# A change to a kernel

A Trainium2 kernel in raw Bass. Each change is traced through the code before it is run; then its result is given, and at the end why.

## The inputs

From the reference program:

~~~python
D_MODEL = 1024
BATCH = 1
SEQ = 1024
DEPTH = 2
DEC_BATCH = 8
DEC_SEQ = 4
PAST_LEN = 8192
PAGE_SIZE = 128
N_MIXERS = 2
BRANCH = D_MODEL
HEAD_DIM = 128
N_HEADS = BRANCH // HEAD_DIM
HEAD_DK = HEAD_DIM
HEAD_DV = HEAD_DIM
CONV_W = 3
HGRN_CHUNK = 64
N_CONV_LAYERS = (DEPTH + 1) // 2
N_HGRN_LAYERS = DEPTH // 2
RMS_EPS = 1e-6
LOG_F_FLOOR = -20.0
kernel_name = "hybrid_shortconv_hgrn2_decode_step"
_drawn_inputs = setup_inputs
def setup_inputs(seed: int = 0) -> dict:
    key = jax.random.key(seed)
    ks = jax.random.split(key, 11)
    E = BRANCH
    return {
        "x_prompt": jax.random.normal(ks[0], (BATCH, SEQ, D_MODEL), jnp.float32),
        "x_sample": jax.random.normal(ks[1], (DEC_BATCH, DEC_SEQ, D_MODEL), jnp.float32),
        "state_conv": jax.random.normal(ks[2], (N_CONV_LAYERS, DEC_BATCH, CONV_W - 1, E), jnp.float32),
        "state_hgrn": 0.5 * jax.random.normal(ks[3], (N_HGRN_LAYERS, DEC_BATCH, N_HEADS, HEAD_DK, HEAD_DV), jnp.float32),
        "norm_pre": 1.0 + 0.05 * jax.random.normal(ks[4], (DEPTH, D_MODEL), jnp.float32),
        "w_in": jax.random.normal(ks[5], (DEPTH, D_MODEL, 4 * E), jnp.float32) * D_MODEL ** -0.5,
        "conv_w": jax.random.normal(ks[6], (N_CONV_LAYERS, CONV_W, E), jnp.float32) * CONV_W ** -0.5,
        "hgrn_lb_logits": 0.5 * jax.random.normal(ks[7], (N_HGRN_LAYERS, E), jnp.float32),
        "hgrn_onorm": 1.0 + 0.05 * jax.random.normal(ks[8], (N_HGRN_LAYERS, HEAD_DV), jnp.float32),
        "w_out": jax.random.normal(ks[9], (DEPTH, E, D_MODEL), jnp.float32) * E ** -0.5,
        "norm_post": 1.0 + 0.05 * jax.random.normal(ks[10], (DEPTH, D_MODEL), jnp.float32),
    }
def setup_inputs(seed=0):
    import zlib
    import numpy as np
    out = dict(_drawn_inputs(seed))
    spreads = {}
    factors = {}
    for name, (base, spread) in spreads.items():
        noise = np.random.default_rng([zlib.crc32(name.encode()), seed]).standard_normal(out[name].shape)
        drawn = base * np.exp(spread * noise) if base else spread * noise
        out[name] = __import__('jax').numpy.asarray(drawn.astype(out[name].dtype))
    for name, factor in factors.items():
        out[name] = (out[name] * factor).astype(out[name].dtype)
    return out
~~~

## The kernel

This version passes the check below. Parts that the changes do not touch are left out, as marked.

~~~python
from contextlib import ExitStack
import concourse.bass as bass
from concourse import mybir
F32 = mybir.dt.float32
F32R = mybir.dt.float32r
U8 = mybir.dt.uint8
ALU = mybir.AluOpType
ACT = mybir.ActivationFunctionType
AX = mybir.AxisListType
P = 128
D = 1024
KT = D // P
NP = 1024
NB, NS = 8, 4
NSAMP = NB * NS
T = NP + NSAMP
CH = T // 3
NCH = 3
# ... lines 19 to 21 left out
QSCALE = float(P) ** -0.5
# ... lines 23 to 27 left out
HT, QT = T // 2, T // 4
NQ = 4
KH = KT // 2
PRODUCTS = ("m1", "m2", "m6", "m7", "m5", "m4", "m3")
ORDER2 = (4, 0, 5, 1, 6, 2, 8, 3, 7)
PARTS = 4
class Events:
    def __init__(self, sem, names):
        self.sem, self.names = sem, list(names)
        self.index = {n: k for k, n in enumerate(self.names)}
        self.cursor = 0
    def now(self, name):
        assert self.names[self.cursor % len(self.names)] == name, (name, self.names[self.cursor % len(self.names)])
        self.cursor += 1
        return self.sem
    def at(self, round_, name):
        return round_ * len(self.names) + self.index[name] + 1
def build(nc, x_prompt, x_sample, state_conv, state_hgrn, norm_pre, w_in, conv_w, lb_logits, onorm,
          w_out, norm_post, y_prompt, y_sample, conv_p, conv_s, hgrn_p, hgrn_s):
    ctx = ExitStack()
    with ctx:
        def sb(name, shape, dt=F32):
            return ctx.enter_context(nc.sbuf_tensor(name, shape, dt))
        def sem(name):
            return ctx.enter_context(nc.semaphore(name))
        REG = 2 * KT * T
        SLOT = 2 * KH * HT
# ... lines 55 to 59 left out
        arena = sb("arena", [P, ARENA])
# ... lines 61 to 69 left out
        B_OP = {"m1": operand(reg_a, 0), "m2": operand(reg_a, 1), "m6": operand(reg_a, 2), "m7": operand(reg_a, 3),
                "m5": operand(reg_b, 0), "m4": operand(reg_b, 1), "m3": operand(reg_b, 2)}
        o_raw = nc.alloc_sbuf_tensor_at("o_raw", [P, KT * T], F32, offset=reg_b_at + 4 * 3 * SLOT)
        h_raw = o_raw[:, :].rearrange("p (k t) -> p k t", k=KT)
# ... lines 74 to 107 left out
        c_acc = pl.take(T)
        c_m1 = pl.take(HT)
        c_gate = pl.take(T)
# ... lines 111 to 132 left out
        r_K = pl.take(T)
        r_Q, r_f, r_q, r_kr, r_vr, r_g = [pl.take(T) for _ in range(6)]
# ... lines 135 to 137 left out
        r_tt = sb("r_tt", [P, T // 2])
# ... lines 139 to 148 left out
        r_sq = r_Q
# ... lines 150 to 153 left out
        o_t = rows_at(5 * D + 224 + T)
        o_g = rows_at(8 * T + 64)
        o_tr = [rows_at(8 * T + 64 + (1 + i) * D) for i in range(2)]
        assert 8 * T + 64 + 3 * D <= ARENA
        def o_part(i, half):
            rows = (wraw[:, 0].rearrange("p k c -> p (k c)"), wraw[:, 1].rearrange("p k c -> p (k c)"), r_q, r_vr)[i]
            return rows[:, half * HALF:(half + 1) * HALF]
        bank = [ctx.enter_context(nc.psum_tensor(f"bank{i}", [P, 512], F32)) for i in range(8)]
        x1_dram = nc.dram_tensor("x1_scratch", (T, D), F32, kind="Internal").ap()
# ... lines 163 to 167 left out
        bank_free = [sem(f"bank_free{i}") for i in range(4)]
        pool_ev = Events(sem("pool_ev"), ["id0", "id"] + [f"m{m}{s}" for m in MASKED for s in "abc"]
                         + [f"b{g}{s}" for g in range(3) for s in "abc"] + ["d0", "d1", "d2", "qb0"])
        S_AN = Events(sem("start_act_norm"), ["sq", "sd"])
        S_AT = Events(sem("start_act_split"), ["hi"])
        S_DN = Events(sem("start_dve_norm"), ["rs", "xn"])
        S_DT = Events(sem("start_dve_split"), ["ta", "tb"])
        S_LO = Events(sem("start_dve_lo"), ["lo"])
        T_DVE = Events(sem("sums_dve"), ["t1", "t3", "l5", "l7", "t2", "t4", "l6", "l4"])
        T_ACT = Events(sem("sums_act"), ["h5", "h7", "h6", "h4"])
# ... lines 178 to 184 stand in the diff
        M_PE = Events(sem("block_product"), [f"{m}{q}" for m in PRODUCTS for q in range(2)])
        C_ACT = Events(sem("conv_act"), [f"{s}{side}{q}" for side in "ab" for s in ("m1", "u2", "m7") for q in range(2)]
                       + ["g1", "g0"])
# ... lines 188 to 194 stand in the diff
        A_PO = Events(sem("out_act"), ["s0", "s1", "sd1", "sq", "sd2"])
        V_PO = Events(sem("out_dve"), ["ms", "rs", "t0", "t1", "x1", "rs2", "xn"])
        P_TR = Events(sem("turn_pe"), ["ta", "tb"])
        V_TR = Events(sem("turn_dve"), ["ga", "gb", "lo"])
        A_TR = Events(sem("turn_act"), ["hi"])
# ... lines 200 to 206 stand in the diff
                                     "vl", "vs", "am", "as", "w2", "u2", "qb", "k3c", "kl", "w4", "c4", "u4", "w8", "c8", "u8", "w16", "c16", "u16", "w32", "c32", "u32", "ss",
                                     "sn0", "snew", "w64", "c64", "u64"]
                    + [f"s{c}" for c in range(CK)] + ["r0", "r1", "rs", "rss", "on0", "on1", "ons"])
        AR = Events(sem("rec_act"), ["vh", "vt", "kts", "os", "sqs", "kt", "sq0", "sq1", "sd", "sds"])
# ... lines 211 to 218 left out
        NW2, NW3 = NW1 + KT, NW1 + 5 * KT
        LOADED = 2 * (KT - 1)
        G_IN2 = 4 * NQ
        G_OUT2 = G_IN2 + 4 * KT * NCH
        LASTP = 2 * (KT - 1) - 1
        J0_BANK = (0, 1, 2, 7)
        X_BANKS = ((6, 7), (0, 1))
        Y_BANKS, Z_BANKS = (2, 3), (4, 5)
        def wsrc(w, col):
            return w[:, bass.ds(col, P)].rearrange("(k p) c -> p k c", p=P)
        def emptied(n):
            return n + 1
        def bank_use(n):
            return n - KT
# ... lines 233 to 239 left out
        def _(sp):
            def load_w(n, src, slot, half, guard=True):
                if guard:
                    sp.wait_ge(w_lo, n - 1)
                sp.dma_start(wraw[:, slot], src).then_inc(w_in_s[slot], 16)
            def load_input(i):
                r = rows_of(i)
                src = x_prompt[0, i * P:(i + 1) * P, :] if i < 8 else x_sample.rearrange("b s d -> (b s) d")
                sp.dma_start(st_x[i % 3][0:r, :], src).then_inc(x_in[i % 3], 16)
            load_input(0)
            for src, row, n in ((norm_pre, PRE, 2), (norm_post, POST, 2), (conv_w[0], CW, 3), (lb_logits, LBL, 1)):
                sp.dma_start(st_vec[row:row + n * KT, :], src.rearrange("l (k p) -> (l k) p", p=P)).then_inc(vec_in, 16)
# ... lines 252 to 264 left out
            def load_pair(n, side, first=False):
                p = 2 * n + side
                for slot, t in ((0, 1 + 2 * side), (1, 2 * side)):
                    src = wsrc(w_in[0], n * P + (P + COL0[t]))
# ... lines 269 to 272 left out
                    sp.dma_start(wraw[:, slot], src).then_inc(w_in_s[slot], 16)
# ... lines 274 to 313 left out
            load_w(NW3 - 1, wsrc(w_in[1], ZC + (KT - 1) * P), 1, None)
            for k in range(KT):
                load_w(NW3 + k, wrows(w_out[1], k), k % 2, None)
# ... lines 317 to 340 left out
        def _(pool):
# ... lines 342 to 356 left out
            for g in range(3):
                own = bmask[g * NSAMP:(g + 1) * NSAMP, :]
                pool.memset(own, 1.0).then_inc(pool_ev.now(f"b{g}a"), 1)
# ... lines 360 to 385 left out
        def _(pe):
# ... lines 387 to 390 left out
            for k in range(KT):
                mm = nc.tensor.transpose(bank[6][:, k * 16:(k + 1) * 16], st_row[0:16, k * P:(k + 1) * P],
                                         ident[0:16, 0:16])
                if k < NQ:
                    mm.then_inc(bank_free[k], 1)
# ... lines 396 to 409 left out
            def group(b, w, src, c, use, mid=None):
                pe.wait_ge(bank_free[b], emptied(use))
# ... lines 412 to 421 left out
            def first_group(g):
                t, q = (g % 2, g // 2) if g < 2 * NQ else (g // NQ, g % NQ)
                b = J0_BANK[g % 4]
                pe.wait_ge(bank_free[g % 4], emptied(g // 4))
# ... lines 426 to 428 left out
                cols = slice(q % 2 * QT, (q % 2 + 1) * QT)
                for k in range(KT):
                    src = B_OP[(("m1", "m4"), ("m2", "m3"))[k // KH][q // 2]]
# ... lines 432 to 454 left out
            def pair_products(j, side, first=False):
# ... lines 456 to 458 left out
                def x_free(q):
                    if not first:
                        if side == 0:
                            pe.wait_ge(C_DVE.sem, C_DVE.at(j - 2, f"u1{q}"))
                        else:
                            pe.wait_ge(O_DVE.sem, O_DVE.at(j - 2, f"acc1{q}"))
                    elif side == 0:
                        pe.wait_ge(bank_free[3], emptied(NQ))
                    else:
                        pe.wait_ge(bank_free[q], emptied(NQ))
                def y_free(q):
# ... lines 470 to 473 left out
                    else:
                        pe.wait_ge(bank_free[2], emptied(NQ))
# ... lines 476 to 484 left out
                block_product(p, "m6", X, False, lambda q: pe.wait_ge(C_ACT.sem, C_ACT.at(j - 1, f"m1{s}{q}")))
                block_product(p, "m7", Z_BANKS, True, z_free)
                block_product(p, "m5", X, False, lambda q: pe.wait_ge(C_ACT.sem, C_ACT.at(j - 1, f"u2{s}{q}")))
                if first and side == 0:
                    pe.wait_ge(T_DVE.sem, T_DVE.at(0, "l4"))
                block_product(p, "m4", Z_BANKS, False, lambda q: pe.wait_ge(C_ACT.sem, C_ACT.at(j - 1, f"m7{s}{q}")))
# ... lines 491 to 525 left out
            def first_rows(i):
                if i == 0:
                    for q in range(2):
                        pe.wait_ge(O_DVE.sem, O_DVE.at(KT - 2, f"acc1{q}"))
# ... lines 530 to 580 left out
            def rec(h, s, last):
# ... lines 582 to 584 left out
                elif s == 1:
                    for c in range(NCH):
                        pe.wait_ge(bank_free[c], emptied(bank_use(NW2) + 2 + 4 * h))
# ... lines 588 to 663 left out
            def iteration(j, last):
                base = NW2 - 1 + 4 * j
                for t in range(4):
                    runs = list(tile(base + t, (1 + t) % 2, bank_use(base + t)))
                    for c in range(NCH):
# ... lines 669 to 673 left out
            def part(n, ks):
                if ks[0] == 0:
                    if n >= NCH:
                        pe.wait_ge(part_moved, n - 2)
                    else:
                        pe.wait_ge(bank_free[n], emptied(bank_use(NW3)))
# ... lines 680 to 683 left out
            def first_parts(*ks):
                for k in ks:
                    pe.wait_ge(w_lo, NW3 + k + 1)
                    if k == 0:
                        pe.wait_ge(o_lo, KT - 1)
                    for n in range(NCH):
# ... lines 690 to 693 left out
            runs = list(tile(NW3 - 1, 1, bank_use(NW3 - 1)))
# ... lines 695 to 708 left out
            for n, i in enumerate(ORDER2):
# ... lines 710 to 713 left out
                elif n == 1:
# ... lines 715 to 718 left out
                if n == 0:
                    pe.wait_ge(o_lo, KT)
                    pe.wait_ge(w_lo, NW3 + KT)
                products(KT - 1, where, wout_tile(reg_a, KT - 1), o1, i, i < PARTS, True).then_inc(y_done, 1)
        @block.scalar
        def _(act):
            A = nc.scalar.activation
            def split_hi(s, half, used, dst=None):
                act.wait_ge(w_in_s[s], (half + LOADED) * 16)
                act.wait_ge(proj_done, used)
                A(wsplit[:, s, 0] if dst is None else dst, wraw[:, s], ACT.Copy).then_inc(w_hi, 1)
            def normalise(i):
# ... lines 731 to 734 left out
                A(reg_b[0:r, 0:D], st_x[i % 3][0:r, :], ACT.Square,
                  accum_out=small[0:r, i:i + 1]).then_inc(S_AN.now("sq"), 1)
                act.wait_ge(S_AN.sem, S_AN.at(i, "sq"))
                A(small[0:r, 16 + i:17 + i], small[0:r, i:i + 1], ACT.Sqrt, bias=eps[0:r, :],
                  scale=1.0 / D).then_inc(S_AN.now("sd"), 1)
            def first_hi(t):
                act.wait_ge(w_in_s[t % 2], 16 * (t // 2 + 1))
                if t >= 2:
                    act.wait_ge(proj_done, 2 * NQ - 1 + t % 2)
                A(wsplit[:, t % 2, 0], wraw[:, t % 2], ACT.Copy).then_inc(w_hi, 1)
            def token_hi(q):
                act.wait_ge(S_DT.sem, S_DT.at((2, 4, 6, 8)[q], "tb"))
                for kk in range(2):
                    ins = A(B_OP[(("m1", "m4"), ("m2", "m3"))[kk][q // 2]][0][:, :, q % 2 * QT:(q % 2 + 1) * QT],
                            h_raw[:, kk * KH:(kk + 1) * KH, q * QT:(q + 1) * QT], ACT.Copy)
                ins.then_inc(S_AT.now("hi"), 1)
            us = c_u[:, UL:].rearrange("p (b s) -> p b s", b=NB)
            def first_v(q):
                act.wait_ge(proj_done, 2 * q + 1)
                b = (0, 2)[q % 2]
                a, e = q * QT, min((q + 1) * QT, NP)
                ins = A(c_u[:, 2 + a:2 + e], bank[b][:, 0:e - a], ACT.Copy)
                if q == NQ - 1:
                    ins = A(us[:, :, 2:], bank[b][:, e - a:QT].rearrange("p (b s) -> p b s", b=NB), ACT.Copy)
                ins.then_inc(bank_free[b], 1)
            act.wait_ge(eps_set, 1)
            A(small[:, 47:48], eps[:, :], ACT.Sqrt)
# ... lines 762 to 777 left out
            A(st_lb[:, 1], st_lb[:, 0], ACT.Exp).then_inc(K_ACT, 1)
            first_v(2)
            first_v(3)
            def sums_hi(name, event, dst):
                act.wait_ge(T_DVE.sem, T_DVE.at(0, event))
                kk, tt = {"t1": (0, 0), "t3": (0, 1), "t2": (1, 1), "t4": (1, 0)}[event]
                if event == "t4":
                    act.wait_ge(proj_done, 4 * NQ)
                A(B_OP[dst][0], h_raw[:, kk * KH:(kk + 1) * KH, tt * HT:(tt + 1) * HT],
                  ACT.Copy).then_inc(T_ACT.now(name), 1)
            def block_hi(p, name, first=False):
                if name == "m1":
                    act.wait_ge(w_in_s[1], 16 * p + 48)
                elif name == "m4":
                    act.wait_ge(w_in_s[0], 16 * p + 48)
                elif name in ("m6", "m7", "m5", "m3"):
# ... lines 794 to 796 left out
                elif name in ("m1", "m2"):
                    act.wait_ge(proj_done, 3 * NQ)
                elif name in ("m6", "m7"):
                    act.wait_ge(proj_done, 4 * NQ)
                A(w_block(name)[0], A_RAW[name], ACT.Copy).then_inc(W_HI.now(name), 1)
            first_hi(2)
            sums_hi("h5", "t1", "m5")
            sums_hi("h7", "t3", "m7")
            first_hi(3)
            sums_hi("h6", "t2", "m6")
            for name in ("m1", "m2"):
                block_hi(0, name, True)
# ... lines 809 to 815 stand in the diff
            def move(j, what, s, banks, product, dst, guard):
                p = 2 * j - 2 + "ab".index(s)
                for q in range(2):
                    act.wait_ge(M_PE.sem, M_PE.at(p, f"{product}{q}"))
                    if q == 0 and guard is not None:
                        guard()
                    A(dst[:, q * QT:(q + 1) * QT], bank[banks[q]][:, 0:QT], ACT.Copy).then_inc(C_ACT.now(f"{what}{s}{q}"), 1)
            def conv_pair(j, side, first=False, last=False):
# ... lines 824 to 826 left out
                following = not (last and side)
                m1_free = u2_free = m7_free = None
                if side:
                    m1_free = lambda: act.wait_ge(C_DVE.sem, C_DVE.at(j - 1, "c11a1"))
                    u2_free = lambda: act.wait_ge(C_DVE.sem, C_DVE.at(j - 1, "u0"))
# ... lines 832 to 838 stand in the diff
                    block_hi(p + 1, "m1")
                    block_hi(p + 1, "m2")
                else:
                    out_hi(0)
                    for k in range(4):
                        conv_o_hi(k)
                move(j, "u2", s, X, "m6", c_gate[:, 0:HT], u2_free)
# ... lines 846 to 850 left out
                move(j, "m7", s, Z_BANKS, "m7", c_gate[:, HT:], m7_free)
                if following:
                    block_hi(p + 1, "m7")
                    block_hi(p + 1, "m5")
                else:
                    out_hi(1)
# ... lines 857 to 868 stand in the diff
                else:
                    act.wait_ge(O_DVE.sem, O_DVE.at(k - 1, "o"))
                act.wait_ge(M_PE.sem, M_PE.at(LASTP, ("m11", "m21", "m61", "m71")[k // 2]))
                A(planes(reg_a)[0][:, k], o_raw[:, k * T:(k + 1) * T], ACT.Copy).then_inc(oc_hi, 1)
            def out_hi(k):
# ... lines 874 to 876 left out
                A(wout_tile(reg_b, k)[0].rearrange("p (k c) -> p k c", k=KT), wraw[:, n % 2], ACT.Copy).then_inc(w_hi, 1)
# ... lines 878 to 888 left out
            for half in range(2):
                act.wait_ge(tail_pe, 2)
                A(c_last18[0:18, half * 512:(half + 1) * 512], bank[6 + half][0:18, :], ACT.Copy).then_inc(tail_act, 1)
            def square(src, dst, ev, name, col, r):
                A(dst[0:r, :], src, ACT.Square, accum_out=small[0:r, col:col + 1]).then_inc(ev.now(name), 1)
            def col(n, what):
                return 8 * (n % 2) + ("a", "b", "ms", "sd", "rs", "ms2", "sd2", "rs2").index(what)
            def root(n, src, dst, r, scale=1.0 / D):
                return A(small[0:r, col(n, dst):col(n, dst) + 1], small[0:r, col(n, src):col(n, src) + 1], ACT.Sqrt,
# ... lines 898 to 906 left out
            def turned_hi(i):
                r = rows_of(i)
                act.wait_ge(V_TR.sem, V_TR.at(i, "gb"))
                A(planes(reg_a)[0][:, :, i * P:i * P + r], o_tr[i % 2].rearrange("p (k t) -> p k t", k=KT)[:, :, 0:r],
                  ACT.Copy).then_inc(A_TR.now("hi"), 1)
            def evac(kind, c, done, h):
                act.wait_ge(proj_done, done)
                src = bank[c][:, 0:CH]
                cols = slice(c * CH, (c + 1) * CH)
# ... lines 916 to 924 stand in the diff
                    A(r_f[:, cols], src, ACT.Sigmoid)
                    A(r_kr[:, cols], src, ACT.Sigmoid, scale=-1.0).then_inc(bank_free[c], 1)
            for k in range(5, KT):
                out_hi(k)
            act.wait_ge(cout, 32)
            squares_y(0)
            for i in range(TT):
# ... lines 932 to 946 left out
                else:
                    evac("v", 0, G_IN2 + 1, None)
            turned_hi(TT - 1)
            def turn_hi(h):
                act.wait_ge(o_rdy, h + 1)
                A(reg_b[:, bass.ds(h * 2 * T, T)], r_o, ACT.Copy).then_inc(o_hi, 1)
            states = r_s.rearrange("p (b v) -> p b v", b=NB)
            def rec(h, s, last):
                if s == 1:
# ... lines 956 to 959 left out
                    act.dma_start(states, state_hgrn[0, :, bass.ds(h, 1)].rearrange("b h k v -> k (b h) v")).then_inc(s0_in, 16)
                    act.wait_ge(PR.sem, PR.at(h, "vt"))
                    A(v_stk[0:STK, :], bank[7][0:STK, P:2 * P], ACT.Copy).then_inc(AR.now("vh"), 1)
                    for half in range(2):
                        ins = A(r_vt[:, half * 512:(half + 1) * 512], bank[5 + half][:, :], ACT.Copy)
# ... lines 965 to 967 left out
                elif s == 4:
                    act.wait_ge(PR.sem, PR.at(h, "kst"))
                    act.wait_ge(pool_rec, h + 1)
                    A(kv_stk[0:STK, CK * P:], bank[7][0:STK, 0:P], ACT.Copy).then_inc(AR.now("kts"), 1)
                elif s == 5:
                    act.wait_ge(PR.sem, PR.at(h, "os"))
                    A(r_os[0:NSAMP, :], bank[7][0:NSAMP, 0:P], ACT.Copy).then_inc(AR.now("os"), 1)
                    act.wait_ge(AR.sem, AR.at(h, "os"))
                    A(bank[7][0:NSAMP, P:2 * P], r_os[0:NSAMP, :], ACT.Square,
                      accum_out=small[0:NSAMP, CK:CK + 1]).then_inc(AR.now("sqs"), 1)
                elif s == 7:
                    act.wait_ge(VR.sem, VR.at(h, "snew"))
                    act.dma_start(hgrn_s[0, :, bass.ds(h, 1)].rearrange("b h k v -> k (b h) v"), states).then_inc(s0_out, 16)
                elif s == 8:
                    act.wait_ge(PR.sem, PR.at(h, "kt"))
                    for half in range(2):
                        ins = A(r_kt[:, half * 512:(half + 1) * 512], bank[5 + half][:, :], ACT.Copy)
                    ins.then_inc(AR.now("kt"), 1)
                elif s == 10:
                    act.wait_ge(PR.sem, PR.at(h, "o1"))
                    for half in range(2):
                        A(r_sq[:, half * 512:(half + 1) * 512], bank[3 + half][:, :], ACT.Square).then_inc(AR.now(f"sq{half}"), 1)
                    act.wait_ge(VR.sem, VR.at(h, "r1"))
                    A(small[:, 16:16 + CK], small[:, 0:CK], ACT.Sqrt, bias=eps[:, :], scale=1.0 / P).then_inc(AR.now("sd"), 1)
                    A(small[0:NSAMP, 16 + CK:17 + CK], small[0:NSAMP, CK:CK + 1], ACT.Sqrt, bias=eps[0:NSAMP, :],
                      scale=1.0 / P).then_inc(AR.now("sds"), 1)
                    act.wait_ge(VR.sem, VR.at(h, f"s{CK - 1}"))
                    act.dma_start(hgrn_p[0, 0, bass.ds(h, 1)].rearrange("h k v -> k (h v)"),
                                  r_s[:, (CK - 1) * P:]).then_inc(sp_out, 16)
            for n, (i, c) in enumerate(FIRST):
# ... lines 998 to 1001 left out
                if n:
                    evac("vqf"[i], c, G_IN2 + n + 1, None)
# ... lines 1004 to 1007 left out
            def iteration(j, last):
                for t, kind in enumerate("qzvf"):
                    for c in range(NCH):
                        if c == 0:
                            split_hi(t % 2, 2 * j + (NW2 + t) // 2 + 1, G_IN2 - 3 + 3 * t + 12 * j)
                        evac(kind, c, G_IN2 - 3 + 3 * t + c + 1 + 12 * j, j - 1)
# ... lines 1014 to 1017 left out
            def move_parts(first, last):
                for n in range(first, last):
                    act.wait_ge(part_done, n + 1)
                    A(o_part(n // 2, n % 2), bank[n % 3][:, :], ACT.Copy).then_inc(part_moved, 1)
            def split_out(k):
                split_hi(k % 2, (NW3 + k) // 2 + 1, G_OUT2, wout_tile(reg_a, k)[0].rearrange("p (k c) -> p k c", k=KT))
            split_hi(0, NW3 // 2 + 1, G_OUT2 - 3)
            for s in range(12):
                if 2 <= s < 5:
                    evac("z", s - 2, G_OUT2 - 3 + s - 1, None)
# ... lines 1028 to 1030 left out
                if s == 9:
                    act.wait_ge(w_lo, NW3 + KT)
# ... lines 1033 to 1038 left out
            def squares_2(n):
# ... lines 1040 to 1045 left out
                for half in range(2):
                    if i < PARTS:
                        act.wait_ge(V_Y.sem, V_Y.at(i, f"y{half}"))
                    src = o_part(i, half) if i < PARTS else bank[2 * (n % 4) + half]
                    square(src[0:r, :], o_n[n % 2][:, half * HALF:(half + 1) * HALF], A_P2,
# ... lines 1051 to 1057 left out
        def _(dve):
# ... lines 1059 to 1079 left out
            def token_lo(q):
                dve.wait_ge(S_AT.sem, S_AT.at(q, "hi"))
                cols = slice(q % 2 * QT, (q % 2 + 1) * QT)
                for kk in range(2):
                    op = B_OP[(("m1", "m4"), ("m2", "m3"))[kk][q // 2]]
                    ins = V.tensor_tensor(op[1][:, :, cols], h_raw[:, kk * KH:(kk + 1) * KH, q * QT:(q + 1) * QT],
                                          op[0][:, :, cols].bitcast(F32), ALU.subtract)
# ... lines 1087 to 1089 left out
            def first_u(q):
                dve.wait_ge(proj_done, 2 * q + 2)
                dve.wait_ge(bank_free[2 * q % 4], emptied(2 * q // 4 + 1))
                b = J0_BANK[(2 * q + 1) % 4]
                a, e = q * QT, min((q + 1) * QT, NP)
                ins = V.tensor_tensor(c_u[:, 2 + a:2 + e], c_u[:, 2 + a:2 + e], bank[b][:, 0:e - a], ALU.mult)
                if q == NQ - 1:
                    ins = V.tensor_tensor(us[:, :, 2:], us[:, :, 2:], bank[b][:, e - a:QT].rearrange("p (b s) -> p b s", b=NB),
                                          ALU.mult)
                ins.then_inc(bank_free[(2 * q + 1) % 4], 1)
# ... lines 1100 to 1104 left out
            for i in range(9):
# ... lines 1106 to 1108 left out
                for half, name in enumerate(("ta", "tb")):
                    dve.wait_ge(S_PE.sem, S_PE.at(i, name))
                    src = bank[((3, 4), (5, 6))[i % 2][half]][:, :].rearrange("p (k t) -> p k t", k=4)[:, :, 0:r]
                    g = cst[:, PRE + 4 * half:PRE + 4 * half + 4].unsqueeze(2).broadcast_to([P, 4, r])
                    V.tensor_tensor(h_raw[:, 4 * half:4 * half + 4, i * P:i * P + r], src, g, ALU.mult).then_inc(S_DT.now(name), 1)
# ... lines 1114 to 1133 left out
            def taps(j, ev, round_):
                V.tensor_copy(us[:, :, 0:2], c_st[:, bass.ds(j * 2 * NB, 2 * NB)]
                              .rearrange("p (b w) -> p b w", b=NB)).then_inc(ev.now("st"), 1)
                for w in range(3):
                    ins = V.tensor_copy(c_w[:, w:w + 1], cst[:, bass.ds(j + CW + w * KT, 1)])
# ... lines 1139 to 1148 left out
                V.tensor_copy(c_last[:, bass.ds(j * 18, 2)], c_u[:, NP:NP + 2])
                V.tensor_copy(c_last[:, bass.ds(j * 18 + 2, 16)].rearrange("p (b w) -> p b w", b=NB),
                              us[:, :, NS:]).then_inc(ev.now("last"), 1)
            B11, B12 = h_raw[:, 0:KH, 0:HT], h_raw[:, 0:KH, HT:]
            B21, B22 = h_raw[:, KH:, 0:HT], h_raw[:, KH:, HT:]
            def sums_lo(name, hi_name, src, dst):
                dve.wait_ge(T_ACT.sem, T_ACT.at(0, hi_name))
                V.tensor_tensor(B_OP[dst][1], src, B_OP[dst][0].bitcast(F32), ALU.subtract).then_inc(T_DVE.now(name), 1)
            def block_sums(p, *names):
                for name in names:
# ... lines 1159 to 1162 left out
                    elif name == "s1":
                        dve.wait_ge(W_LO.sem, W_LO.at(p, "s3"))
                        ins = V.tensor_tensor(A21, A21, A22, ALU.add)
                    elif name == "s2":
# ... lines 1167 to 1183 left out
            for c in (1, 3):
                dve.wait_ge(bank_free[c], emptied(2))
# ... lines 1186 to 1190 left out
            for q in range(NQ):
                dve.wait_ge(proj_done, 2 * NQ + q + 1)
                cols = slice(q * QT, (q + 1) * QT)
                V.tensor_tensor(c_acc[:, cols], bank[J0_BANK[q]][:, 0:QT], c_acc[:, cols], ALU.mult).then_inc(bank_free[q], 1)
            dve.wait_ge(T_DVE.sem, T_DVE.at(0, "l7"))
            V.tensor_tensor(B22, B22, B11, ALU.subtract).then_inc(T_DVE.now("t2"), 1)
            dve.wait_ge(T_DVE.sem, T_DVE.at(0, "t2"))
            V.tensor_tensor(B21, B21, B22, ALU.subtract).then_inc(T_DVE.now("t4"), 1)
            sums_lo("l6", "h6", B22, "m6")
# ... lines 1200 to 1209 stand in the diff
                dve.wait_ge(bank_free[q], emptied(NQ))
            V.tensor_tensor(o_raw[:, 0:T], o_raw[:, 0:T], c_acc, ALU.mult).then_inc(F_DVE.now("o"), 1)
            def combine(j, what, s, moved, product, banks, dst, src):
                p = 2 * j - 2 + "ab".index(s)
                for q in range(2):
                    dve.wait_ge(C_ACT.sem, C_ACT.at(j - 1, f"{moved}{s}{q}"))
                    dve.wait_ge(M_PE.sem, M_PE.at(p, f"{product}{q}"))
                    cols = slice(q * QT, (q + 1) * QT)
                    V.tensor_tensor(dst[:, cols], src[:, cols], bank[banks[q]][:, 0:QT],
                                    ALU.add).then_inc(C_DVE.now(f"{what}{s}{q}"), 1)
            def conv_o_lo(k):
                dve.wait_ge(oc_hi, k + 1)
                hi, lo = planes(reg_a)
                V.tensor_tensor(lo[:, k], o_raw[:, k * T:(k + 1) * T], hi[:, k].bitcast(F32), ALU.subtract).then_inc(oc_lo, 1)
# ... lines 1224 to 1226 left out
            def last_half(j):
                for q in range(2):
                    dve.wait_ge(M_PE.sem, M_PE.at(2 * j - 1, f"m3{q}"))
                    cols = slice(HT + q * QT, HT + (q + 1) * QT)
                    V.tensor_tensor(c_acc[:, cols], bank[X_BANKS[1][q]][:, 0:QT], c_acc[:, cols],
                                    ALU.mult).then_inc(O_DVE.now(f"acc1{q}"), 1)
# ... lines 1233 to 1240 stand in the diff
                s = "ab"[side]
                X = X_BANKS[side]
                following = not (last and side)
                if side == 0:
# ... lines 1245 to 1250 left out
                else:
                    for q in range(2):
                        dve.wait_ge(M_PE.sem, M_PE.at(p - 1, f"m3{q}"))
                        a, e = HT + q * QT, min(HT + (q + 1) * QT, NP)
                        bk = bank[X_BANKS[0][q]]
                        ins = V.tensor_tensor(c_u[:, 2 + a:2 + e], bk[:, 0:e - a], c_gate[:, a:e], ALU.mult)
                        if q:
                            ins = V.tensor_tensor(us[:, :, 2:], bk[:, e - a:QT].rearrange("p (b s) -> p b s", b=NB),
                                                  c_gate[:, e:].rearrange("p (b s) -> p b s", b=NB), ALU.mult)
# ... lines 1260 to 1265 left out
                    V.tensor_tensor(c_acc[:, 0:HT], c_acc[:, 0:HT], c_m1, ALU.mult).then_inc(C_DVE.now("acc0"), 1)
# ... lines 1267 to 1275 left out
                combine(j, "c22", s, "m7", "m5", X, c_gate[:, HT:], c_gate[:, HT:])
# ... lines 1277 to 1281 left out
                combine(j, "c21", s, "u2", "m4", Z_BANKS, c_gate, c_gate)
                if side == 0:
                    dve.wait_ge(C_DVE.sem, C_DVE.at(j - 1, "c21a1"))
                    V.tensor_tensor(c_u[:, 2:2 + HT], c_u[:, 2:2 + HT], c_gate[:, 0:HT], ALU.mult).then_inc(C_DVE.now("u0"), 1)
# ... lines 1286 to 1302 left out
            def scaled_y(n, r, V_ev, A_ev, sources, x_ready):
# ... lines 1304 to 1308 left out
                for half in range(2):
                    part = slice(half * HALF, (half + 1) * HALF)
# ... lines 1311 to 1315 left out
            def turned(i):
# ... lines 1317 to 1321 left out
                for half, (name, g_name) in enumerate((("ta", "ga"), ("tb", "gb"))):
                    dve.wait_ge(P_TR.sem, P_TR.at(i, name))
                    src = bank[6 + half][:, :].rearrange("p (k t) -> p k t", k=4)[:, :, 0:r]
                    first = PRE + KT + 4 * half
                    g = cst[:, first:first + 4].unsqueeze(2).broadcast_to([P, 4, r])
                    V.tensor_tensor(dst[:, 4 * half:4 * half + 4, 0:r], src, g, ALU.mult).then_inc(V_TR.now(g_name), 1)
# ... lines 1328 to 1360 left out
            def level(h, m):
# ... lines 1362 to 1365 left out
                _, qr = pairs(r_Q[:, 0:NP], m)
# ... lines 1367 to 1371 left out
                if m >= 32:
                    for i in range(64 // m):
                        rows, cols = slice(2 * i * m, (2 * i + 1) * m), slice((2 * i + 1) * m, (2 * i + 2) * m)
                        dst = r_am[rows, :].rearrange("p (c t) -> p c t", c=CK)[:, :, cols]
# ... lines 1376 to 1385 left out
            def every(ap, n, i):
                return ap.rearrange("p (b n) -> p b n", n=n)[:, :, i]
            def prepare(h):
                V.tensor_copy(lbh[:, :].unsqueeze(2), lb[:, :, bass.ds(h, 1)]).then_inc(VR.now("lb"), 1)
                for c in range(NCH):
# ... lines 1391 to 1397 stand in the diff
                dve.wait_ge(VR.sem, VR.at(h, "fa"))
                V.tensor_scalar(r_f, r_f, F_FLOOR, None, ALU.max).then_inc(VR.now("f"), 1)
                dve.wait_ge(VR.sem, VR.at(h, "f"))
                V.tensor_tensor(r_tt[:, :], every(r_f, 2, 0), every(r_f, 2, 1), ALU.mult).then_inc(VR.now("tt"), 1)
            def gate(h):
                dve.wait_ge(ot_done, h + 1)
                for a, b, src in ((0, 512, bank[5][:, :]), (512, NP, bank[6][:, :]), (NP, T, bank[7][:, 256:256 + NSAMP])):
                    ins = V.scalar_tensor_tensor(r_o[:, a:b], src, cst[:, ONRM:ONRM + 1], r_g[:, a:b], ALU.mult, ALU.mult)
                ins.then_inc(o_rdy, 1)
            def turn_lo(h):
                dve.wait_ge(o_hi, h + 1)
                V.tensor_tensor(reg_b[:, bass.ds(h * 2 * T + T, T)], r_o, reg_b[:, bass.ds(h * 2 * T, T)].bitcast(F32),
                                ALU.subtract).then_inc(o_lo, 1)
            def rec(h, s, last):
                inv_f = r_am[:, 0:T // 2].rearrange("p (b two) -> p b two", two=2)
                inv_t = r_am[:, T // 2:3 * T // 4]
# ... lines 1414 to 1419 left out
                elif s == 1:
                    dve.wait_ge(VR.sem, VR.at(h, "rt"))
                    for ap, i, factor, name in ((r_Q, 0, inv_f[:, :, 0], "q0"), (r_Q, 2, every(r_f, B4, 2), "q2"),
                                                (r_Q, 3, every(r_tt[:, :], 2, 1), "q3"),
# ... lines 1424 to 1428 left out
                    third = slice(2 * NSAMP, 3 * NSAMP)
# ... lines 1430 to 1434 left out
                elif s == 3:
# ... lines 1436 to 1444 left out
                    four = [ap.rearrange("p (b n) -> p b n", n=B4) for ap in (r_Q, r_K)]
                    for i, ap in enumerate(four):
                        ins = V.tensor_tensor(ap, ap, every(r_tt[:, :], 2, i).unsqueeze(2).broadcast_to([P, T // B4, B4]),
# ... lines 1448 to 1452 left out
                    V.tensor_copy(r_qb[:, :].rearrange("p (b s) -> p b s", b=NB)[:, :, 0:NS],
                                  r_Q[:, NP:].rearrange("p (b s) -> p b s", b=NB)).then_inc(VR.now("qb"), 1)
# ... lines 1455 to 1457 left out
                elif 4 <= s <= 6:
                    if s == 4:
                        dve.wait_ge(AR.sem, AR.at(h, "kts"))
                        second = slice(NSAMP, 2 * NSAMP)
# ... lines 1462 to 1464 left out
                elif s == 7:
# ... lines 1466 to 1476 left out
                elif s == 9:
                    dve.wait_ge(PR.sem, PR.at(h, "u"))
                    dve.wait_ge(s0_out, h * 16 + 16)
                    for c in range(CK):
                        cols = slice(c * P, (c + 1) * P)
                        src = bank[5 + c // 4][:, (c % 4) * P:(c % 4 + 1) * P]
                        if c == 0:
                            ins = V.tensor_copy(r_s[:, cols], src)
                        else:
                            dve.wait_ge(VR.sem, VR.at(h, f"s{c - 1}"))
                            ins = V.scalar_tensor_tensor(r_s[:, cols], r_s[:, (c - 1) * P:c * P], r_tt[:, c * 64:c * 64 + 1],
                                                         src, ALU.mult, ALU.add)
                        ins.then_inc(VR.now(f"s{c}"), 1)
                elif s == 10:
# ... lines 1491 to 1499 left out
                    for half in range(2):
                        V.tensor_tensor(r_kt[:, half * 512:(half + 1) * 512].rearrange("p (c v) -> p c v", c=4),
                                        bank[3 + half][:, :].rearrange("p (c v) -> p c v", c=4),
                                        small[:, 32 + 4 * half:36 + 4 * half].unsqueeze(2).broadcast_to([P, 4, P]),
# ... lines 1504 to 1519 stand in the diff
            def iteration(j, last):
# ... lines 1521 to 1530 stand in the diff
            iteration(1, None)
            with dve.Fori(2, KT) as j:
                iteration(j, j - 2)
# ... lines 1534 to 1545 stand in the diff
            for n, i in enumerate(ORDER2):
                r = rows_of(i)
                if n:
                    dve.wait_ge(V_P2.sem, V_P2.at(n - 1, "x"))
                sources = [bank[2 * (n % 4) + half] for half in range(2)]
# ... lines 1551 to 1561 left out
def kernel(**inputs):
# ... lines 1563 to 1567 left out
    for name in _INS:
        a = _np.ascontiguousarray(inputs[name])
        arrays[f"in_{name}"] = a
        args.append(nc.dram_tensor(f"in_{name}", a.shape, F32, kind="ExternalInput").ap())
    for i, shape in enumerate(_OUTS):
        args.append(nc.dram_tensor(f"out_{i}", shape, F32, kind="ExternalOutput").ap())
# ... lines 1574 to 1576 left out
~~~

## The check

Each version is built for the chip and then run in the instruction-level simulator with its race detector on. The run must end, and the outputs must be finite and agree with the reference within bounds. A version can fail by a data race, a semaphore race, a deadlock, NaN or inf, wrong values, a read of memory that it has not written, or a refusal by the build. The simulator fills memory that was never written with NaN and refuses most reads of bytes that still belong to an earlier tile.

## Change 1, to the kernel above

~~~diff
--- before.py
+++ after.py
@@ -178,7 +178,6 @@
         S_PE = Events(sem("start_pe"), ["ta", "tb"])
         eps_set = sem("eps_set")
         K_PE, K_DVE, K_ACT = sem("const_pe"), sem("const_dve"), sem("const_act")
-        F_ACT = Events(sem("first_act"), [f"g{q}" for q in range(NQ)])
         F_DVE = Events(sem("first_dve"), ["st", "cw", "a0", "a1", "a2", "last", "o"])
         W_HI = Events(sem("block_hi"), PRODUCTS)
         W_LO = Events(sem("block_lo"), ["s3", "s1", "m1", "m2", "s2", "s4", "m6", "m7", "m5", "m4", "m3"])
@@ -188,7 +187,7 @@
         PAIR = [f"c{x}{{}}{q}" for x in ("11", "22", "21") for q in range(2)]
         C_DVE = Events(sem("conv_dve"), [n.format("a") for n in PAIR] + ["u0", "u10", "u11", "st", "cw", "a0", "a1", "a2", "last"]
                        + [n.format("b") for n in PAIR[0:2]] + ["acc0"] + [n.format("b") for n in PAIR[2:]])
-        O_DVE = Events(sem("conv_out_dve"), ["acc10", "acc11", "oz", "o"])
+        O_DVE = Events(sem("conv_out_dve"), ["acc10", "acc11", "o"])
         oc_hi, oc_lo = sem("conv_o_hi"), sem("conv_o_lo")
         tail_pe, tail_act = sem("state_pe"), sem("state_act")
         y_done, w_used, part_done, part_moved = sem("y_done"), sem("w_out_used"), sem("part_done"), sem("part_moved")
@@ -200,7 +199,6 @@
         A_P2 = Events(sem("out2_act"), ["s0", "s1", "sd1"])
         V_P2 = Events(sem("out2_dve"), ["ms", "rs", "t0", "t1", "x"])
         V_Y = Events(sem("out2_sum"), ["y0", "y1"])
-        q_sig, z_sig = sem("q_sig"), sem("z_sig")
         PR = Events(sem("rec_pe"), ["vt", "dg", "L4", "kst", "L8", "os", "L16", "us", "L32", "L64",
                                     "kt", "u", "o0", "o1"])
         VR = Events(sem("rec_dve"), ["lb", "v3", "qc", "k", "fa", "f", "tt", "rf", "rt", "q0", "q2", "q3", "k0", "k2", "k3",
@@ -809,7 +807,7 @@
             for q in range(NQ):
                 act.wait_ge(proj_done, 3 * NQ + q + 1)
                 act.wait_ge(T_DVE.sem, T_DVE.at(0, "t2"))
-                A(o_raw[:, q * QT:(q + 1) * QT], bank[J0_BANK[q]][:, 0:QT], ACT.Sigmoid).then_inc(F_ACT.now(f"g{q}"), 1)
+                A(o_raw[:, q * QT:(q + 1) * QT], bank[J0_BANK[q]][:, 0:QT], ACT.Silu).then_inc(bank_free[q], 1)
             for name in ("m6", "m7", "m5", "m4"):
                 block_hi(0, name, True)
             sums_hi("h4", "t4", "m4")
@@ -832,7 +830,7 @@
                     m7_free = lambda: act.wait_ge(C_DVE.sem, C_DVE.at(j - 1, "u11"))
                 elif not first:
                     m1_free = lambda: act.wait_ge(C_DVE.sem, C_DVE.at(j - 2, "acc0"))
-                    u2_free = m7_free = lambda: act.wait_ge(O_DVE.sem, O_DVE.at(j - 2, "oz"))
+                    u2_free = m7_free = lambda: act.wait_ge(C_ACT.sem, C_ACT.at(j - 2, "g0"))
                 block_hi(p, "m3", first and side == 0)
                 move(j, "m1", s, X, "m1", c_m1, m1_free)
                 if following:
@@ -857,12 +855,12 @@
                     conv_o_hi(6)
                 if side:
                     act.wait_ge(C_DVE.sem, C_DVE.at(j - 1, "c22b1"))
-                    A(o_raw[:, bass.ds(j * T + HT, HT)], c_gate[:, HT:], ACT.Sigmoid).then_inc(C_ACT.now("g1"), 1)
+                    A(o_raw[:, bass.ds(j * T + HT, HT)], c_gate[:, HT:], ACT.Silu).then_inc(C_ACT.now("g1"), 1)
                 if following:
                     block_hi(p + 1, "m4")
                 if side:
                     act.wait_ge(C_DVE.sem, C_DVE.at(j - 1, "c21b1"))
-                    A(o_raw[:, bass.ds(j * T, HT)], c_gate[:, 0:HT], ACT.Sigmoid).then_inc(C_ACT.now("g0"), 1)
+                    A(o_raw[:, bass.ds(j * T, HT)], c_gate[:, 0:HT], ACT.Silu).then_inc(C_ACT.now("g0"), 1)
             def conv_o_hi(k):
                 if k == 0:
                     act.wait_ge(F_DVE.sem, F_DVE.at(0, "o"))
@@ -916,9 +914,9 @@
                 if kind == "q":
                     if h is not None and c == 0:
                         act.wait_ge(VR.sem, VR.at(h, "qc"))
-                    A(r_q[:, cols], src, ACT.Sigmoid).then_inc(q_sig, 1)
+                    A(r_q[:, cols], src, ACT.Silu).then_inc(bank_free[c], 1)
                 elif kind == "z":
-                    A(r_g[:, cols], src, ACT.Sigmoid).then_inc(z_sig, 1)
+                    A(r_g[:, cols], src, ACT.Silu).then_inc(bank_free[c], 1)
                 elif kind == "v":
                     A(r_vr[:, cols], src, ACT.Copy).then_inc(bank_free[c], 1)
                 else:
@@ -1200,10 +1198,6 @@
             block_sums(0, "s3", "s1")
             block_lo(0, "m1", "m2")
             block_sums(0, "s2", "s4")
-            for q in range(NQ):
-                dve.wait_ge(F_ACT.sem, F_ACT.at(0, f"g{q}"))
-                cols = slice(q * QT, (q + 1) * QT)
-                V.tensor_tensor(o_raw[:, cols], bank[J0_BANK[q]][:, 0:QT], o_raw[:, cols], ALU.mult).then_inc(bank_free[q], 1)
             block_lo(0, "m6", "m7", "m5", "m4")
             sums_lo("l4", "h4", B21, "m4")
             for q in range(NQ):
@@ -1233,8 +1227,7 @@
             def gated(j):
                 own = o_raw[:, bass.ds(j * T, T)]
                 dve.wait_ge(C_ACT.sem, C_ACT.at(j - 1, "g0"))
-                V.tensor_tensor(own, own, c_gate, ALU.mult).then_inc(O_DVE.now("oz"), 1)
-                dve.wait_ge(O_DVE.sem, O_DVE.at(j - 1, "oz"))
+                dve.wait_ge(O_DVE.sem, O_DVE.at(j - 1, "acc11"))
                 V.tensor_tensor(own, own, c_acc, ALU.mult).then_inc(O_DVE.now("o"), 1)
             def conv_pair(j, side, first=False, last=False):
                 p = 2 * j - 2 + side
@@ -1391,7 +1384,7 @@
                     dve.wait_ge(bank_free[c], emptied(bank_use(NW2) + 3 + 4 * h))
                 V.tensor_copy(r_vt[:, CK * P:CK * P + STK].rearrange("p (g t) -> p g t", g=3),
                               r_vr[:, NP:].unsqueeze(1).broadcast_to([P, 3, NSAMP])).then_inc(VR.now("v3"), 1)
-                V.tensor_copy(r_Q, r_q).then_inc(VR.now("qc"), 1)
+                V.tensor_scalar(r_Q, r_q, QSCALE, None, ALU.mult).then_inc(VR.now("qc"), 1)
                 dve.wait_ge(VR.sem, VR.at(h, "lb"))
                 V.tensor_scalar(r_K, r_kr, lbh[:, 1:2], None, ALU.mult).then_inc(VR.now("k"), 1)
                 V.tensor_scalar(r_f, r_f, lbh[:, 1:2], lbh[:, 0:1], ALU.mult, ALU.add).then_inc(VR.now("fa"), 1)
@@ -1504,16 +1497,7 @@
                                         ALU.mult).then_inc(VR.now(f"on{half}"), 1)
                     V.tensor_scalar(r_kt[0:NSAMP, CK * P:], r_os[0:NSAMP, :], small[0:NSAMP, 32 + CK:33 + CK], None,
                                     ALU.mult).then_inc(VR.now("ons"), 1)
-            def evac(kind, c, j):
-                sig, buf = (q_sig, r_q) if kind == "q" else (z_sig, r_g)
-                cols = slice(c * CH, (c + 1) * CH)
-                dve.wait_ge(sig, 3 * j + (c + 1))
-                V.scalar_tensor_tensor(buf[:, cols], buf[:, cols], QSCALE if kind == "q" else 1.0, bank[c][:, 0:CH],
-                                       ALU.mult, ALU.mult).then_inc(bank_free[c], 1)
-            evac("q", 0, 0)
-            evac("q", 1, 0)
             split_lo(NW2 + 3, 0)
-            evac("q", 2, 0)
             split_lo(NW2 + 4, 1)
             for k in range(3):
                 dve.wait_ge(stored[k], 48)
@@ -1521,10 +1505,6 @@
                 prepare(j - 1)
                 for t, kind in enumerate("qzvf"):
                     for c in range(NCH):
-                        if kind == "q":
-                            evac("q", c, j)
-                        elif kind == "z":
-                            evac("z", c, j - 1)
                         rec(j - 1, 3 * t + c, last)
                         if c == 0:
                             split_lo(4 * j + (NW2 + t + 1), t % 2)
@@ -1534,12 +1514,12 @@
             prepare(KT - 1)
             split_lo(NW3 + 1, 0)
             for s in range(12):
-                if 2 <= s < 5:
-                    evac("z", s - 2, KT - 1)
                 rec(KT - 1, s, KT - 2)
                 for k in SPLIT_OUT.get(s, ()):
                     hi, lo = [w.rearrange("p (k c) -> p k c", k=KT) for w in wout_tile(reg_a, k)]
                     split_lo(NW3 + k + 1, k % 2, lo, hi)
+            for c in range(NCH):
+                dve.wait_ge(bank_free[c], emptied(bank_use(NW3)))
             gate(KT - 1)
             turn_lo(KT - 1)
             dve.wait_ge(g_in, 32)
~~~

### Trace

1. The hunks, in order.
- Declarations: `F_ACT`, `q_sig` and `z_sig` go, and `O_DVE` shrinks to `["acc10", "acc11", "o"]`.
- First gate: ACT writes `Silu` of `bank[J0_BANK[q]]` (banks 0, 1, 2, 7) into `o_raw` and increments `bank_free[q]`.
- `conv_pair` on ACT: the guard on `c_gate` becomes `C_ACT.at(j - 2, "g0")`, and `g1` and `g0` become `Silu`.
- `evac` on ACT: q into `r_q` and z into `r_g` become `Silu`, each incrementing `bank_free[c]`.
- DVE loses the four first-gate products, the `oz` product and its own `evac`. `gated` gains a wait on `acc11`.
- `prepare` scales by `QSCALE` in the `r_Q` write. Three `bank_free` waits precede `gate(KT - 1)`.

2. Arithmetic. Sigmoid times the same PSUM value is silu, so each replaced pair matches. The Trainium skill lists `Silu` among the ScalarE functions, lets ScalarE read PSUM, and states that the compiler normally loads the needed table. `tensor_scalar(r_Q, r_q, QSCALE, None, ALU.mult)` is fp32 SBUF to SBUF, in the form of the `r_K` line after it.

3. Does any reader of `r_q` now miss the scale? ACT overwrites `r_q` for the next head after `VR.at(h, "qc")` alone. A reader of the old head after `qc` would already race there, so `qc` is the only consumer, and its result carries the scale.

4. First gate counts. `bank_free[q]` starts with 1 from the transposes; uses 0, 1 and 2 bring it to 4. Group 12+q waits `emptied(3)` = 4. ACT waits `proj_done` at 13+q, then increments to 5 = `emptied(NQ)`. One increment per use remains, and it can only follow the matmul that waited for 4, so the count has no competing writer.

5. Removed waits on `F_ACT`: DVE later multiplies `o_raw[:, 0:T]` by `c_acc`. Is the ACT write visible by then? `dve.wait_ge(bank_free[q], emptied(NQ))` stands inside the `for q in range(NQ)` loop before that product, and the value 5 now comes from the Silu itself. The overwrite of h_raw's first row still waits for `t2`, the last subtraction shown that reads `B11`.

6. DVE no longer stalls between `block_sums(0, "s2", "s4")` and `block_lo(0, "m6", ...)`. PE could now see the banks released before those sums are done. Its operands have their own events: `T_DVE.at(0, "l4")` is printed before m4, and `W_LO` and `T_DVE` order the DVE side. The remaining operand waits in `block_product` are left out.

7. Renumbered `O_DVE`. Pair 1 is round 0: acc10=1, acc11=2, o=3; pair 2 is 4, 5, 6; pair 7 (round 6) is 19, 20, 21. Issue order is `last_half` then `gated`, as the asserted old order acc10, acc11, oz, o requires. Every printed use of `at` recomputes from the list.

8. `gated(j)` reads `own` and `c_acc`. `own` comes from g1 then g0 on ACT, a FIFO, and g0 is awaited. The second half of `c_acc` comes from acc10 and acc11, now awaited at `at(j - 1, "acc11")`. The first half comes from acc0, an earlier DVE instruction whose completion precedes acc11 on the strict FIFO. The skill warns that the pipeline drain alone does not make a same-engine read safe; here a semaphore on the later acc11 is awaited, so nothing rests on the drain.

9. `c_gate` reuse. For pair 2, side 0, ACT waits `C_ACT.at(0, "g0")`, pair 1's gate. Could DVE still be using `c_gate`? g0 itself waited `c21b1`, the last combine into the buffer, and u0, u10, u11 and c22b come earlier on DVE. g1 read the upper half before g0. The `oz` reader is gone, so nothing outlives g0. The awaited increment was issued earlier on the same queue, hence no cycle; pair 7 waits round 5 likewise.

10. Recurrence counts, with b = `bank_use(NW2)`. Head 0 uses b..b+2 (v, q, f). Iteration 1 uses b+3..b+6 (q1, z0, v1, f1). `prepare(0)` waits `emptied(b + 3)`, covering q0; `prepare(1)` waits `emptied(b + 7)`, covering q1 and z0. The wait already in `prepare` therefore orders ACT's `r_q` before `qc`.

11. z before `gate`. The printed iteration body has no call to gate after its loop, and `iteration(j, j - 2)` hands the previous head to `rec`, so gate(j-2) runs after `prepare(j - 1)`. That prepare has seen z(j-2) released. The last head has no later prepare. The new loop waits `emptied(bank_use(NW3))`, which needs tile NW3-1, the last z, emptied in all three banks. ACT supplies it at s = 2..4 without needing `gate(KT - 1)`, so it terminates.

12. Does ACT overwrite `r_g` while gate(j-2) reads it? The old Sigmoid wrote the same columns at the same queue place. By s=1 ACT waits `PR.at(h, "vt")`, a result PE puts in banks 5, 6 and 7, the banks gate reads. The PE wait on gate, and the exact place of gate in `rec`, are left out. DVE's q evacuation for chunk 0 preceded `rec` step 0, so its removal takes no protection from z's first chunk.

13. The old z evacuation also held PE, and so ACT's later `r_f` write, behind DVE. Is `r_f` now exposed? The f branch has no wait beyond `proj_done`. In iteration j, f is evacuated at t=3, after ACT's s=7, which executes `act.wait_ge(VR.sem, VR.at(h, "snew"))`. That event follows fa, f, tt and the q2, k0 steps that read `r_f`; the k read of `r_kr` also precedes it. For v, ACT has already waited for `qc`, after v3, and PE's vt precedes the v tile in PE order.

14. Tail. `move_parts` writes over `r_q` and `r_vr`; `first_parts` waits `o_lo, KT - 1`, which DVE raises in rec(KT-1), after `prepare(KT - 1)` read both. PE's `part` waits the same `bank_free` value the new DVE loop uses.

15. Removing DVE's three startup evacuations leaves `split_lo(NW2 + 3, 0)` earlier in time. Its own handshake is left out, but ACT's `split_hi` waits `proj_done` for the slot before raising `w_hi`.

16. No fault was found. The riskiest accesses are gate's read of the ACT-written `r_g`, closed by `prepare`'s `bank_free` wait and the new loop before `gate(KT - 1)`, and the `r_f` write, closed by `snew`. What remains open is hidden transitive ordering through the removed DVE evacuations. The forecast is a pass.

Verdict before the run: it passes the check (chance of passing: 82 in 100).

### Result

The version passed the check. It also gave the right result on a Trainium2 chip.

## Why change 1 passed

A near version failed with a data race:

~~~text
RaceCondition: Single-core race (core 0)
READ(arena) without proper synchronization with prior op WRITE(arena) which is DVE instruction #152, but this READ is only synchronized with DVE instructions through #150.
Prior Instruction I-5538 : DVE TensorTensor wait:S[block_product]>=R[DVE_tmp_5535] out=[dt.float32@arena_set+6098:[[11800, 128], [1, 264]]] in=[dt.float32@bank0_set:[[512, 128], [1, 264]], dt.float32@arena_set+6098:[[11800, 128], [1, 264]]] op=AluOpType.mult  update:S[conv_out_dve]++1
[cut]
~~~

From that version to this one:

~~~diff
--- before.py
+++ after.py
@@ -1228,4 +1228,5 @@
                 own = o_raw[:, bass.ds(j * T, T)]
                 dve.wait_ge(C_ACT.sem, C_ACT.at(j - 1, "g0"))
+                dve.wait_ge(O_DVE.sem, O_DVE.at(j - 1, "acc11"))
                 V.tensor_tensor(own, own, c_acc, ALU.mult).then_inc(O_DVE.now("o"), 1)
             def conv_pair(j, side, first=False, last=False):
~~~

The easiest place to break is `gated`. Its product reads all of `c_acc`, whose upper half `last_half` has just written on the same engine under `acc10` and `acc11`. In the old kernel the wait on `oz`, a DVE instruction issued after `acc11`, covered those writes. Deleting `oz` deletes that wait; the wait on `g0` only carries back DVE work up to `c21b1`. The new line `dve.wait_ge(O_DVE.sem, O_DVE.at(j - 1, "acc11"))` takes its place.

The near version lacks exactly that line. Its message names the prior write: a DVE `TensorTensor` with `op=AluOpType.mult`, 264 columns (T/4), input `bank0_set`, after a wait on `block_product`, updating `conv_out_dve`. `X_BANKS[1][0]` is bank 0, so this is the q=0 product, `acc10`, instruction #152; the read was ordered only through #150. The message does not name the reader, but the one line that differs stands directly before the product in `gated`, which reads all of `c_acc`.

The rule comes from the Trainium skill's VectorE page and agrees with the message: program order and the drain do not make a same-engine read-after-write safe. No chip run of the near version is shown; stale values there are possible.

The trace in hindsight. The forecast was right. Step 8 decided it: it took the two operands of the product in `gated`, `own` and `c_acc`, and closed the upper half of `c_acc` with the new `acc11` wait, resting nothing on the drain; it did not say that the removed wait on `oz` had covered those writes before. The counts recompute: 5 for the first gate, 19 to 21 for round 6, `emptied(b + 7)` for `prepare(1)`. One wording is too wide: step 2 speaks of a PSUM value for every replaced pair, but `g1` and `g0` read `c_gate` in SBUF; the arithmetic is the same. 

The last step ranked `r_g` and `r_f` as riskiest, while the near version broke at step 8's place. Steps 6, 12 and 15 rested partly on left-out lines: operand waits in `block_product`, the gate's place in `rec`, and the `split_lo` handshake. The pass settles those doubts, and the hidden ordering through the removed DVE evacuations, for the simulator.

To carry over. When a VectorE instruction and its semaphore wait are removed, list the earlier VectorE writes which that wait also covered, and check that each later VectorE read of them still has a wait at or after the last such write.
